# A change to a kernel

A Trainium2 kernel in Tile. Each change is traced through the code before it is run; then its result is given, and at the end why.

## The inputs

From the reference program:

~~~python
D_MODEL = 1024
BATCH = 1
SEQ = 256
DEPTH = 2
N_HEADS_A = 8
HEAD_DIM_A = 64
D_A = N_HEADS_A * HEAD_DIM_A
ATTN_PATTERNS = ((128, 1), (512, 4), (2048, 16))
ATTN_BLOCK = 128
NUM_BUCKETS = 32
MAX_DISTANCE = 2048
N_HEADS_M = 4
HEAD_DIM_M = 128
D_M = N_HEADS_M * HEAD_DIM_M
CONV_K = 4
MLSTM_CHUNK = 128
P_IN = 3 * D_A + 2 * D_M
D_FF = 2816
N_EXPERTS = 8
TOP_K = 2
D_FF_E = 3584
N_DENSE = (DEPTH + 1) // 2
N_MOE = DEPTH // 2
ALPHA = (2.0 * DEPTH) ** 0.25
BETA = (8.0 * DEPTH) ** -0.25
LN_EPS = 1e-5
CONV_CH = D_MODEL // 4
CONV_WIDTH = 31
MOBA_HEADS = 4
MOBA_HEAD_DIM = D_MODEL // 16
MOBA_WIDTH = MOBA_HEADS * MOBA_HEAD_DIM
MOBA_BLOCK = 256
MOBA_TOPK = 3
MOBA_Q_CHUNK = 64
GLA_HEADS = 4
GLA_WIDTH = D_MODEL // 2
GLA_DV = GLA_WIDTH // GLA_HEADS
GLA_DK = GLA_DV // 2
GLA_GATE_RANK = 16
GLA_TAU = 16.0
GLA_CHUNK = 32
MIX_WIDTH = CONV_CH + MOBA_WIDTH + GLA_WIDTH
FFN_CONV_WIDTH = 3
NORM_EPS = 1e-6
NEG_INF = -1e30
COL_A = 2 * CONV_CH
COL_B = 3 * MOBA_WIDTH
def setup_inputs(seed=0):
    out = dict(first_inputs(seed))
    for name, value in second_inputs(seed + 1).items():
        if name != "x":
            out[name + "_2"] = value
    return out
def setup_inputs(seed=0):
    import zlib
    import numpy as np
    out = dict(_drawn_inputs(seed))
    spreads = {}
    factors = {'b_gate': 8.0,
     'conv_b': 2.947,
     'm_norm_g': 6.485,
     'router_b': 7.921,
     'conv_b_2': 2.705,
     'conv_ln_b_2': 6.216,
     'gla_gate_b_2': 2.734,
     'ffn_conv_b_2': 3.057}
    for name, (base, spread) in spreads.items():
        noise = np.random.default_rng([zlib.crc32(name.encode()), seed]).standard_normal(out[name].shape)
        drawn = base * np.exp(spread * noise) if base else spread * noise
        out[name] = __import__('jax').numpy.asarray(drawn.astype(out[name].dtype))
    for name, factor in factors.items():
        out[name] = (out[name] * factor).astype(out[name].dtype)
    return out
~~~

## The kernel

This version passes the check below. Parts that the changes do not touch are left out, as marked.

~~~python
import math
from contextlib import ExitStack
import numpy as np
import concourse.bass as bass
import concourse.tile as tile
from concourse import mybir
F32 = mybir.dt.float32
F32R = mybir.dt.float32r
I32 = mybir.dt.int32
U32 = mybir.dt.uint32
AF = mybir.ActivationFunctionType
OP = mybir.AluOpType
AX = mybir.AxisListType
P = 128
D = 1024
KD = D // P
T = 256
TB = T // P
DEPTH = 2
D_A = 512
H_A, HD_A = 8, 64
H_M, HD_M = 4, 128
N_BUCKETS, MAX_DIST = 32, 2048
PATTERNS = ((128, 1), (512, 4), (2048, 16))
D_FF = 2816
N_E, D_E = 8, 3584
SLOTS = 128
ALPHA = (2.0 * DEPTH) ** 0.25
LN_EPS = 1e-5
NORM_EPS = 1e-6
# ... lines 31 to 37 stand in the diff
        nc = self.nc
        pool = lambda name, **k: ctx.enter_context(tc.tile_pool(name=name, **k))
        self.cp = pool("const", bufs=1)
        self.xp = pool("x", bufs=1)
        self.wp = pool("w", bufs=3)
        self.sp = pool("small", bufs=2)
        self.pm = pool("mm", bufs=4, space=bass.MemoryType.PSUM)
# ... lines 45 to 54 stand in the diff
        nc.vector.memset(self.ones, 1.0)
    def mm(self):
        return self.pm.tile([P, 512], F32, name="mm")
    def tp(self):
        return self.pt.tile([P, 512], F32, name="tp")
    def split(self, hi, lo, src):
        self.nc.scalar.copy(hi, src)
        self.nc.vector.tensor_sub(lo, src, hi.bitcast(F32))
    def weights(self, src, kb, n):
        raw = self.wp.tile([P, WCOLS], F32, name="raw", bufs=4)
        hi = self.wp.tile([P, WCOLS], F32R, name="whi")
        lo = self.wp.tile([P, WCOLS], F32R, name="wlo")
        view = lambda t: t[:, :kb * n].rearrange("p (k n) -> p k n", n=n)
        self.nc.sync.dma_start(view(raw), src.rearrange("(k p) n -> p k n", p=P))
        self.split(hi[:, :kb * n], lo[:, :kb * n], raw[:, :kb * n])
        return view(hi), view(lo)
    def mul3(self, out, lhs, rhs, start, stop):
        mm = self.nc.tensor.matmul
        mm(out, lhs[0], rhs[0], start=start, stop=False)
        mm(out, lhs[0], rhs[1], start=False, stop=False)
        mm(out, lhs[1], rhs[0], start=False, stop=stop)
    def gemm_t(self, w, xT, done, n=256):
        K, N = w.shape
        kb = K // P
        xh, xl = xT
        for c in range(0, N, n):
            wh, wl = self.weights(w[:, c:c + n], kb, n)
            for f in range(0, n // P, 2):
                bank = self.mm().rearrange("p (f t) -> p f t", t=T)
                for j in range(2):
                    s = slice((f + j) * P, (f + j + 1) * P)
                    for k in range(kb):
# ... lines 87 to 109 stand in the diff
        bank = self.tp()
        for j in range(4):
            self.nc.tensor.transpose(bank[:, j * P:(j + 1) * P], src[:, j * P:(j + 1) * P], self.ident)
        v = bank.rearrange("p (j t) -> p j t", t=P)
        t = slice(b * P, (b + 1) * P)
        self.split(xT[0][:, k0:k0 + 4, t], xT[1][:, k0:k0 + 4, t], v)
# ... lines 116 to 120 left out
    def row_bcast(self, pool, name, src, n, tag=None):
        t = pool.tile([P, n], F32, name=name, tag=tag or name)
        self.nc.gpsimd.dma_start(t, bass.AP(tensor=src.tensor, offset=src.offset, ap=[[0, P], [1, n]]))
        return t
    def columns(self, pool, name, rows):
        n = sum(r.shape[0] for r in rows)
        out = pool.tile([P, n], F32, name=name)
        flat = []
        for r in rows:
            flat += [(r, i) for i in range(r.shape[0])]
        for c0 in range(0, n, P):
            part = flat[c0:c0 + P]
            m = len(part)
            raw = self.sp.tile([P, P], F32, name="rows")
            i = 0
            while i < m:
                r, r0 = part[i]
                j = i
                while j < m and part[j][0] is r:
                    j += 1
                self.nc.gpsimd.dma_start(raw[i:j], r[r0:r0 + j - i])
                i = j
            bank = self.tp()
            self.nc.tensor.transpose(bank[:, :m], raw[:m], self.ident[:m, :m])
            self.nc.vector.tensor_copy(out[:, c0:c0 + m], bank[:, :m])
        return out
    def first_xT(self):
        xT = self.new_xT()
        for b in range(TB):
            for k in range(0, KD, 4):
                self.transposed(xT, k, b, self.X[:, b, k * P:(k + 4) * P])
        return xT
    def layer_norm(self, G, B, b, xT=None):
        nc, X = self.nc, self.X
# ... lines 155 to 167 left out
    def rms(self, G, b, out, xT=None):
        nc, X = self.nc, self.X
# ... lines 170 to 173 left out
        for j in range(2):
            s = slice(j * 512, (j + 1) * 512)
            nc.vector.scalar_tensor_tensor(out[:, s], X[:, b, s], rs, G[:, s], op0=OP.mult, op1=OP.mult)
            if xT is not None:
                self.transposed(xT, 4 * j, b, out[:, s])
    def residual(self, ps, b, alpha):
        for j in range(2):
            s = slice(j * 512, (j + 1) * 512)
            if alpha == 1.0:
                self.nc.vector.tensor_add(self.X[:, b, s], self.X[:, b, s], ps[b][j])
# ... lines 184 to 206 stand in the diff
            nc.scalar.copy(self.Tb[:, h:h + 2].rearrange("p h k -> p (h k)"), bank)
    def softmax_head(self, pool, qT, kT, off, blk, bias):
        nc = self.nc
        r = slice(off, off + 64)
# ... lines 211 to 217 stand in the diff
        nc.vector.tensor_reduce(mn[:, 0:1], p[:, 0:128], axis=AX.X, op=OP.min)
        nc.vector.tensor_reduce(mn[:, 1:2], p[:, 128:384], axis=AX.X, op=OP.min)
        return p, mn
# ... lines 221 to 228 stand in the diff
        for j in range(3):
            nc.tensor.transpose(bank[:, j * P:(j + 1) * P], p[:, j * P:(j + 1) * P], self.ident)
        pT = pool.tile([P, 3, P], F32, name="att_pT", bufs=2)
        nc.scalar.copy(pT.rearrange("p j q -> p (j q)"), bank[:, :384])
        return pT
    def dilated(self, pool, qT, kT, v, yT):
        nc = self.nc
        Y = None
        for h in range(H_A):
            blk, off = h // 2, (h % 2) * 64
            p, mn = self.softmax_head(pool, qT, kT, off, blk, self.Tb[:, h])
            den = pool.tile([P, 2], F32, name="att_den", bufs=3)
# ... lines 241 to 243 left out
            nc.vector.tensor_scalar(p[:, 128:384], p[:, 128:384], den[:, 1:2], None, op0=OP.mult)
            pT = self.transpose_p(pool, p)
            if h % 4 == 0:
                Y = self.tp().rearrange("p (b t) -> p b t", t=T)
# ... lines 248 to 250 left out
            nc.tensor.matmul(y[:, 128:256], vh(0), pT[:, 1], start=True, stop=False)
            nc.tensor.matmul(y[:, 128:256], vh(1), pT[:, 2], start=False, stop=True)
# ... lines 253 to 271 stand in the diff
            for j in range(1, 4):
# ... lines 273 to 279 stand in the diff
            dst = vT if s == 2 else qk[:, s]
            for h in range(0, H_M, 2):
                bank = self.tp()
                for j in range(2):
                    src = xm[:, h + j, 3:3 + T] if s == 2 else xc[:, h + j]
                    nc.tensor.matmul(bank[:, j * T:(j + 1) * T], wm[:, s, h + j], src, start=True, stop=True)
                nc.scalar.copy(dst[:, h:h + 2].rearrange("p h t -> p (h t)"), bank)
        v1 = pool.tile([P, TB, H_M, HD_M + 1], F32, name="v1")
        nc.vector.memset(v1[:, :, :, HD_M:], 1.0)
# ... lines 289 to 297 left out
        kt = pool.tile([P, H_M, P], F32, name="kw")
        nc.scalar.copy(kt.rearrange("p h d -> p (h d)"), ktok)
        gp = self.tp()
        for b in range(TB):
            t = slice(b * P, (b + 1) * P)
            for i in range(12):
                src = vT[:, i - 8, t] if i >= 8 else qk[:, i // 4, i % 4, t]
# ... lines 305 to 316 left out
        nc.scalar.activation(er, er, AF.Exp, scale=-1.0)
        nc.scalar.activation(er, er, AF.Ln, bias=1.0)
# ... lines 319 to 327 left out
        nc.scalar.activation(er, er, AF.Exp, scale=-1.0)
# ... lines 329 to 335 left out
        Dx = pool.tile([P, TB, H_M, P], F32, name="t4c")
        for b in range(TB):
            t = slice(b * P, (b + 1) * P)
            bank = self.tp()
            for h in range(H_M):
                o = bank[:, h * P:(h + 1) * P]
                sel = self.sel4[:, h]
# ... lines 343 to 354 left out
        for h in range(0, H_M, 2):
            bank = self.tp()
            for j in range(2):
                nc.tensor.matmul(bank[:, j * 256:j * 256 + HD_M + 1], kt[:, h + j], v1[:, 0, h + j], start=True, stop=True)
            nc.scalar.copy(C[:, h:h + 2], bank.rearrange("p (j e) -> p j e", e=256)[:, :, :HD_M + 1])
        st = pool.tile([P, TB, H_M, P], F32, name="t4a")
        for b in range(TB):
            t = slice(b * P, (b + 1) * P)
            bank = self.tp()
            for h in range(H_M):
# ... lines 365 to 371 stand in the diff
            den = pool.tile([P, H_M], F32, name="m_den", bufs=2)
            mv = pool.tile([P, H_M, 2], F32, name="m_mv", bufs=2)
            for h in range(0, H_M, 2):
                bank = self.tp().rearrange("p (j e) -> p j e", e=256)
                banks.append(bank)
                for j in range(2):
                    o = bank[:, j, :HD_M + 1]
# ... lines 379 to 389 left out
            nc.vector.tensor_mul(var, mv[:, :, 1], den)
            nc.vector.tensor_mul(var, var, den)
            rs = pool.tile([P, H_M], F32, name="m_rs", bufs=2)
            self.rsqrt(rs, var, LN_EPS)
            nc.vector.tensor_mul(rs, rs, den)
            for h in range(H_M):
                nc.vector.tensor_scalar(ym[:, b, h], banks[h // 2][:, h % 2, :HD_M], mv[:, h, 0:1], rs[:, h:h + 1],
                                        op0=OP.subtract, op1=OP.mult)
            y = ym[:, b].rearrange("p h e -> p (h e)")
# ... lines 399 to 441 stand in the diff
                    g = gates[i][:, f:f + 2]
                    nc.vector.tensor_mul(g, g, bank)
                    if i:
                        g0 = gates[0][:, f:f + 2]
                        nc.vector.tensor_add(g0, g0, g)
                        self.split(mT[0][:, f:f + 2], mT[1][:, f:f + 2], g0)
# ... lines 448 to 454 stand in the diff
                self.layer_norm(G, B, b, xT)
        return xT
    def ffn(self, xT):
        nc, a, tc = self.nc, self.a, self.tc
# ... lines 459 to 466 stand in the diff
                self.gemm_t(w13[:, f * P:(f + 2) * P], xT, lambda _, bank: nc.scalar.activation(s, bank, AF.Silu))
                def out(_, bank):
# ... lines 469 to 502 stand in the diff
            nc.vector.max(top, lg)
            ix = pool.tile([P, 8], U32, name="r_ix", bufs=2)
# ... lines 505 to 510 left out
            nc.scalar.activation(e, e, AF.Exp)
# ... lines 512 to 531 left out
        most = pool.tile([1, 8], I32, name="r_most")
# ... lines 533 to 543 left out
        bank = self.tp()
# ... lines 545 to 552 left out
        xg = (pool.tile([P, KD, 2, SLOTS], F32R, name="xgh"), pool.tile([P, KD, 2, SLOTS], F32R, name="xgl"))
# ... lines 554 to 567 left out
    def expert(self, pool, e, pl, plT, xg, gate, hook, alpha):
# ... lines 569 to 576 left out
        hT = []
        def up(c):
            bank = self.mm()
            for k0 in range(0, KD, 4):
                wh, wl = self.weights(w13[k0 * P:(k0 + 4) * P, c:c + 512], 4, 512)
                for k in range(4):
                    kk = k0 + k
# ... lines 584 to 599 left out
        ps = [self.mm(), self.mm()]
        nk = D_E // P
        for k0 in range(0, nk, 2):
            wh, wl = self.weights(w2[k0 * P:(k0 + 2) * P], 2, D)
# ... lines 604 to 609 left out
        for n in range(2):
# ... lines 611 to 614 left out
            nc.scalar.mul(y, ps[n], gs)
            self.split(yh, yl, y)
            for b in range(TB):
                out = self.tp()
                t = slice(b * P, (b + 1) * P)
                nc.tensor.matmul(out, plT[:, j, t], yh, start=True, stop=False)
                nc.tensor.matmul(out, plT[:, j, t], yl, start=False, stop=True)
                if alpha != 1.0:
                    nc.vector.scalar_tensor_tensor(self.X[:, b, s], self.X[:, b, s], alpha, out,
# ... lines 624 to 630 stand in the diff
            state[pair] = pl, plT, self.gather(pool, pl, Xs)
        prepare(0)
        for e in range(N_E):
# ... lines 634 to 649 stand in the diff
                nc.vector.tensor_scalar(rank2, rank, -float(SLOTS), None, op0=OP.add)
# ... lines 651 to 657 stand in the diff
        acc = pool.tile([P, 2, T], F32, name="cf_acc")
        for c in range(2):
            nc.vector.tensor_scalar(acc[:, c], hp[:, c, 0:T], cw(0, c), prm[:, o + c:o + c + 1], op0=OP.mult, op1=OP.add)
# ... lines 661 to 666 stand in the diff
                i = (b * 2 + c) * P
                nc.tensor.transpose(tk[:, i:i + P], acc[:, c, b * P:(b + 1) * P], self.ident)
        xn = pool.tile([P, TB, 2 * P], F32, name="cf_xn")
        for b in range(TB):
            src = tk[:, b * 256:(b + 1) * 256]
            s6 = pool.tile([P, 6], F32, name="cf_s6", bufs=2)
            mv = pool.tile([P, 2], F32, name="cf_mv", bufs=2)
            rs = pool.tile([P, 1], F32, name="cf_rs", bufs=2)
            nc.vector.bn_stats(s6, src)
            nc.vector.bn_aggr(mv, s6)
            self.rsqrt(rs, mv[:, 1:2], LN_EPS)
            nc.vector.tensor_scalar(xn[:, b], src, mv[:, 0:1], rs, op0=OP.subtract, op1=OP.mult)
        bk = self.tp()
        for c in range(2):
# ... lines 681 to 689 stand in the diff
        den = pool.tile([P, 4, TB], F32, name="mb_den")
        O = self.tp().rearrange("p (b h e) -> p b h e", b=TB, h=4)
        for h in range(4):
            p, mn = self.softmax_head(pool, qT, kT, (h % 2) * 64, h // 2, self.causal)
            self.exp_head(p, mn, den[:, h])
# ... lines 695 to 716 left out
        bank = self.tp()
# ... lines 718 to 722 left out
    def gla(self, pool, qk, v, gtok, gw, prm, rg, yT):
        nc = self.nc
        o = 2 * CONV_W
        bank = self.tp()
        for b in range(TB):
            nc.tensor.transpose(bank[:16, b * P:(b + 1) * P], gtok[:, b], self.ident)
        gT = pool.tile([16, T], F32, name="g_gT")
        nc.vector.tensor_copy(gT, bank[:16, :T])
        bank = self.tp()
        for c in range(2):
            nc.tensor.matmul(bank[:, c * T:(c + 1) * T], gw[:, c * P:(c + 1) * P], gT, start=True, stop=True)
        xb = pool.tile([P, 2 * T], F32, name="g_xb")
        for c in range(2):
            nc.scalar.activation(xb[:, c * T:(c + 1) * T], bank[:, c * T:(c + 1) * T], AF.Identity,
# ... lines 737 to 743 stand in the diff
        nc.vector.tensor_tensor_scan(Gc, self.rst32, ax, 0.0, op0=OP.mult, op1=OP.add)
        G3 = Gc.rearrange("p (c i) -> p c i", i=CHUNK)
# ... lines 746 to 748 left out
        nc.scalar.activation(eGf, Gc, AF.Exp, scale=1.0 / 16)
        nc.vector.tensor_sub(ax.rearrange("p (c i) -> p c i", i=CHUNK), G3[:, :, CHUNK - 1:].to_broadcast([P, nch, CHUNK]), G3)
        nc.scalar.activation(Gc, Gc, AF.Exp, scale=-1.0 / 16)
        nc.scalar.activation(ax, ax, AF.Exp, scale=1.0 / 16)
# ... lines 753 to 758 left out
        bank = self.tp()
# ... lines 760 to 768 left out
        for r in range(P // CHUNK):
            rows = slice(r * CHUNK, (r + 1) * CHUNK)
# ... lines 771 to 784 left out
        for hh in range(2):
# ... lines 786 to 809 left out
            for b in range(TB):
                for c in range(2):
                    s = slice((2 * c + hh) * P, (2 * c + hh + 1) * P)
                    i = b * 2 + c
                    nc.vector.scalar_tensor_tensor(yc[:, b, s], O[:, i * P:(i + 1) * P], rs[:, i:i + 1], rg[:, b, s],
                                                   op0=OP.mult, op1=OP.mult)
        for b in range(TB):
# ... lines 817 to 839 stand in the diff
            def conv_in(f, bank):
                if f == 0:
# ... lines 842 to 858 stand in the diff
            ps = self.gemm(w[:, 1792:2304], hT)
# ... lines 860 to 891 stand in the diff
                    c = lambda i: prm[:, i * 44 + f + j:i * 44 + f + j + 1]
                    nc.scalar.activation(y[:, j], bank[:, j], AF.Identity, bias=c(3), scale=c(2))
                    nc.vector.scalar_tensor_tensor(y[:, j, 1:], bank[:, j, :T - 1], c(1), y[:, j, 1:], op0=OP.mult, op1=OP.add)
                    nc.vector.scalar_tensor_tensor(y[:, j, 2:], bank[:, j, :T - 2], c(0), y[:, j, 2:], op0=OP.mult, op1=OP.add)
            for f in range(0, nb, 2):
                s = pool.tile([P, 2, T], F32, name="sil", bufs=2)
                g = pool.tile([P, 2, T], F32, name="gat", bufs=2)
                def up(_, bank):
                    conv(f, bank, s)
                    nc.scalar.activation(s, s, AF.Silu)
                def out(_, bank):
                    conv(nb + f, bank, g)
                    nc.vector.tensor_mul(s, s, g)
# ... lines 905 to 911 stand in the diff
        nc, a = self.nc, self.a
        self.lmask = pool.tile([P, P], F32, name="lmask")
        nc.gpsimd.dma_start(self.lmask, a["c_lmask"])
        self.sel4 = pool.tile([4, 4, P], F32, name="sel4")
        nc.gpsimd.dma_start(self.sel4, a["c_sel4"])
        self.rst128 = pool.tile([4, T], F32, name="rst128")
# ... lines 918 to 925 stand in the diff
        nc.vector.memset(self.rst32, 1.0)
        nc.vector.memset(self.rst32[:, 0:2 * T:CHUNK], 0.0)
        self.gmask = pool.tile([P, 4 * P], U32, name="gmask")
# ... lines 929 to 934 stand in the diff
        self.dram = self.ctx.enter_context(tc.tile_pool(name="dram", bufs=1, space=bass.MemoryType.DRAM))
        def dump():
# ... lines 937 to 970 stand in the diff
            for b in range(TB):
                self.rms(G, b, y[:, b])
                nc.sync.dma_start(o[:, b], y[:, b])
def constants():
    f = np.float32
    ident = np.eye(P, dtype=f)
# ... lines 977 to 986 left out
    hot = np.zeros((N_BUCKETS + 1, 384), f)
    ok = n > 0
    hot[bucket[ok], i[ok]] = 1.0
    hot[N_BUCKETS] = np.where(ok, np.log(np.maximum(n, 1)), -BIG)
# ... lines 991 to 1028 left out
~~~

## The check

Each version is built for the chip and then run in the instruction-level simulator with its race detector on. The run must end, and the outputs must be finite and agree with the reference within bounds. A version can fail by a data race, a semaphore race, a deadlock, NaN or inf, wrong values, a read of memory that it has not written, or a refusal by the build. The simulator fills memory that was never written with NaN and refuses most reads of bytes that still belong to an earlier tile. Tile gives a tile its slot at its first write; tiles of one tag take their slots in the order in which the code first writes them, while other ready work may be reordered; a deadlock over slots is found when the kernel is built.

## Change 1, to the kernel above

~~~diff
--- before.py
+++ after.py
@@ -31,7 +31,7 @@
 CONV_W = 31
 CHUNK = 32
 BIG = 1e30
-WCOLS = 2112
+WCOLS = 2048
 class Net:
     def __init__(self, ctx, tc, a):
         self.tc, self.nc, self.a, self.ctx = tc, tc.nc, a, ctx
@@ -45,10 +45,12 @@
         self.pt = pool("tp", bufs=4, space=bass.MemoryType.PSUM)
         self.X = self.xp.tile([P, TB, D], F32, name="X")
         x = a["x"].rearrange("o (b p) d -> p (o b) d", p=P)
-        for b in range(TB):
-            nc.sync.dma_start(self.X[:, b], x[:, b])
         self.ident = self.cp.tile([P, P], F32, name="ident")
-        nc.sync.dma_start(self.ident, a["c_ident"])
+        nc.gpsimd.dma_start(self.ident, a["c_ident"])
+        for b in range(TB):
+            for j in range(2):
+                s = slice(j * 512, (j + 1) * 512)
+                nc.sync.dma_start(self.X[:, b, s], x[:, b, s])
         self.nhalf = self.cp.tile([P, 8], F32, name="nhalf")
         nc.vector.memset(self.nhalf, -0.5)
         self.ones = self.cp.tile([P, P], F32, name="ones")
@@ -87,23 +89,29 @@
                         self.mul3(bank[:, j], (wh[:, k, s], wl[:, k, s]),
                                   (xh[:, k], xl[:, k]), k == 0, k == kb - 1)
                 done(c // P + f, bank)
-    def gemm(self, w, xT, kb=4, n=512, order=None):
+    def gemm(self, w, xT, kb=4, n=512, order=None, tail=2):
         K, N = w.shape
         xh, xl = xT
         nn = N // n
         ps = [[self.mm()[:, :n] for _ in range(nn)] for _ in range(TB)]
         steps = order or list(range(K // P // kb))
-        for i, k0 in enumerate(steps):
-            wh, wl = self.weights(w[k0 * kb * P:(k0 + 1) * kb * P, :], kb, N)
+        groups = [[i] for i in range(len(steps) - tail)] + [list(range(len(steps) - tail, len(steps)))]
+        for group in groups:
+            ws = [self.weights(w[steps[i] * kb * P:(steps[i] + 1) * kb * P, :], kb, N) for i in group]
             for b in range(TB):
                 t = slice(b * P, (b + 1) * P)
-                for k in range(kb):
-                    kk = k0 * kb + k
-                    for j in range(nn):
-                        s = slice(j * n, (j + 1) * n)
-                        self.mul3(ps[b][j], (xh[:, kk, t], xl[:, kk, t]), (wh[:, k, s], wl[:, k, s]),
-                                  i == 0 and k == 0, i == len(steps) - 1 and k == kb - 1)
+                for i, (wh, wl) in zip(group, ws):
+                    for k in range(kb):
+                        kk = steps[i] * kb + k
+                        for j in range(nn):
+                            s = slice(j * n, (j + 1) * n)
+                            self.mul3(ps[b][j], (xh[:, kk, t], xl[:, kk, t]), (wh[:, k, s], wl[:, k, s]),
+                                      i == 0 and k == 0, i == len(steps) - 1 and k == kb - 1)
         return ps
+    def act(self, *args, **kw):
+        i = self.nc.scalar.activation(*args, **kw)
+        self.last_act = i
+        return i
     def new_xT(self):
         return (self.xp.tile([P, KD, T], F32R, name="xh"), self.xp.tile([P, KD, T], F32R, name="xl"))
     def transposed(self, xT, k0, b, src):
@@ -184,23 +192,26 @@
             else:
                 self.nc.vector.scalar_tensor_tensor(self.X[:, b, s], self.X[:, b, s], alpha, ps[b][j],
                                                     op0=OP.mult, op1=OP.add)
-    def bias_table(self, pool):
+    def bias_rows(self, pool):
         nc, a = self.nc, self.a
         rb = pool.tile([N_BUCKETS + 1, H_A], F32, name="rb")
         nc.vector.memset(rb, 1.0)
         nc.gpsimd.dma_start(rb[:N_BUCKETS], a["rel_bias"])
-        hot = pool.tile([N_BUCKETS + 1, 384], F32, name="hot")
+        hot = pool.tile([N_BUCKETS + 1, 384], F32, name="hot", tag="att_p", bufs=2)
         nc.gpsimd.dma_start(hot, a["c_bucket"])
-        J = pool.tile([P, P], F32, name="J")
+        J = pool.tile([P, P], F32, name="J", tag="att_pT", bufs=2)
         nc.gpsimd.dma_start(J, a["c_flip"])
         bank = self.tp()
         nc.tensor.matmul(bank[:H_A, :384], rb, hot, start=True, stop=True)
-        row = pool.tile([H_A, 384], F32, name="row")
+        row = pool.tile([H_A, 384], F32, name="row", tag="att_p", bufs=2)
         nc.vector.tensor_scalar(row, bank[:H_A, :384], -1.0, None, op0=OP.mult)
         dr = self.dram.tile([H_A, 384], F32, name="rowd")
         nc.gpsimd.dma_start(dr, row)
-        hank = pool.tile([P, H_A, T], F32, name="hank")
+        hank = pool.tile([P, H_A, T], F32, name="hank", tag="gate_a")
         nc.gpsimd.dma_start(hank, bass.AP(tensor=dr.tensor, offset=dr.offset, ap=[[1, P], [384, H_A], [1, T]]))
+        return J, hank
+    def bias_table(self, J, hank):
+        nc = self.nc
         for h in range(0, H_A, 2):
             bank = self.tp()
             nc.tensor.matmul(bank, J, hank[:, h:h + 2].rearrange("p h k -> p (h k)"), start=True, stop=True)
@@ -211,7 +222,7 @@
         S = self.tp()
         nc.tensor.matmul(S[:, 0:128], qT[r, blk, 0:128], kT[r, blk, 0:128], start=True, stop=True)
         nc.tensor.matmul(S[:, 128:384], qT[r, blk, 128:256], kT[r, blk, 0:256], start=True, stop=True)
-        p = pool.tile([P, 384], F32, name="att_p", bufs=3)
+        p = pool.tile([P, 384], F32, name="att_p", bufs=2)
         nc.vector.tensor_add(p[:, 0:128], S[:, 0:128], bias[:, 128:256])
         nc.vector.tensor_add(p[:, 128:384], S[:, 128:384], bias)
         mn = pool.tile([P, 2], F32, name="att_mn", bufs=3)
@@ -221,8 +232,8 @@
     def exp_head(self, p, mn, den):
         nc = self.nc
         nc.scalar.activation(p[:, 0:128], p[:, 0:128], AF.Exp, bias=mn[:, 0:1], scale=-1.0, accum_out=den[:, 0:1])
-        nc.scalar.activation(p[:, 128:384], p[:, 128:384], AF.Exp, bias=mn[:, 1:2], scale=-1.0,
-                             accum_out=den[:, 1:2])
+        self.last_exp = nc.scalar.activation(p[:, 128:384], p[:, 128:384], AF.Exp, bias=mn[:, 1:2], scale=-1.0,
+                                             accum_out=den[:, 1:2])
     def transpose_p(self, pool, p):
         nc = self.nc
         bank = self.tp()
@@ -253,19 +264,12 @@
             if h % 4 == 3:
                 s = slice(blk - 1, blk + 1)
                 self.split(yT[0][:, s], yT[1][:, s], Y)
-    def mlstm(self, pool, l, xm, prm, zg):
-        nc, a = self.nc, self.a
+    def mlstm(self, pool, par, xm, zg):
+        nc = self.nc
         scale = HD_M ** -0.5
+        prm = par["prm"]
         cw = lambda j, h: prm[:, 16 + j * 4 + h:17 + j * 4 + h]
-        wm = pool.tile([P, 3, H_M, P], F32, name="wm")
-        for s in range(2):
-            nc.gpsimd.dma_start(wm[:, s], a["w_qk_m"][l, s].rearrange("h d e -> d h e"))
-        nc.gpsimd.dma_start(wm[:, 2], a["w_v_m"][l].rearrange("h d e -> d h e"))
-        wif = pool.tile([P, 12, 8], F32, name="wif")
-        nc.gpsimd.dma_start(wif, a["w_if"][l].rearrange("(b p) e -> p b e", p=P))
-        bif = pool.tile([P, 8], F32, name="bif")
-        bsrc = a["b_if"][l]
-        nc.gpsimd.dma_start(bif, bass.AP(tensor=bsrc.tensor, offset=bsrc.offset, ap=[[0, P], [1, 8]]))
+        wm, wif, bif = par["wm"], par["wif"], par["bif"]
         xc = pool.tile([P, H_M, T], F32, name="t4a")
         for h in range(H_M):
             nc.vector.tensor_scalar(xc[:, h], xm[:, h, 0:T], cw(0, h), prm[:, 32 + h:33 + h], op0=OP.mult, op1=OP.add)
@@ -273,7 +277,11 @@
                 nc.vector.scalar_tensor_tensor(xc[:, h], xm[:, h, j:j + T], cw(j, h), xc[:, h],
                                                op0=OP.mult, op1=OP.add)
         xcf = xc.rearrange("p h t -> p (h t)")
-        nc.scalar.activation(xcf, xcf, AF.Silu)
+        sg = pool.tile([P, H_M * T], F32, name="sg", tag="t4b")
+        last = self.act(sg, xcf, AF.Sigmoid)
+        nc.vector.tensor_mul(xcf, xcf, sg)
+        with self.tc.issue_after(last.ins):
+            nc.scalar.preload_act_table_set("natural_log_exp_and_others")
         qk = pool.tile([P, 2, H_M, T], F32, name="mqk")
         vT = pool.tile([P, H_M, T], F32, name="vT", tag="t4b")
         for s in range(3):
@@ -365,7 +373,7 @@
                 nc.tensor.matmul(bank[:, h * P:(h + 1) * P], qk[:, 1, h, t], qk[:, 0, h, t], start=True, stop=True)
             nc.vector.scalar_tensor_tensor(st[:, b].rearrange("p h t -> p (h t)"), bank, scale,
                                            Dx[:, b].rearrange("p h t -> p (h t)"), op0=OP.mult, op1=OP.mult)
-        ym = pool.tile([P, TB, H_M, HD_M], F32, name="ym", tag="wm")
+        ym = pool.tile([P, TB, H_M, HD_M], F32, name="ym")
         yT = (pool.tile([P, 4, T], F32R, name="ymh", tag="xm"), pool.tile([P, 4, T], F32R, name="yml", tag="t4b"))
         for b in range(TB):
             banks = []
@@ -399,43 +407,64 @@
             nc.vector.tensor_mul(y, y, zg[:, b])
             self.transposed(yT, 0, b, y)
         return yT
-    def mixer(self, l, xT):
+    def mixer_params(self, l):
+        nc, a, pool = self.nc, self.a, self.b1p
+        rows = lambda t: t.rearrange("(r c) -> r c", c=P)
+        par = {"prm": self.columns(pool, "prm", [rows(a["b_gate"][l]),
+                                                 a["conv_w"][l].rearrange("j (b c) -> (j b) c", c=P),
+                                                 rows(a["conv_b"][l])])}
+        wm = par["wm"] = pool.tile([P, 3, H_M, P], F32, name="wm")
+        for s in range(2):
+            nc.gpsimd.dma_start(wm[:, s], a["w_qk_m"][l, s].rearrange("h d e -> d h e"))
+        nc.gpsimd.dma_start(wm[:, 2], a["w_v_m"][l].rearrange("h d e -> d h e"))
+        wif = par["wif"] = pool.tile([P, 12, 8], F32, name="wif")
+        nc.gpsimd.dma_start(wif, a["w_if"][l].rearrange("(b p) e -> p b e", p=P))
+        par["bif"] = self.row_bcast(pool, "bif", a["b_if"][l], 8)
+        return par
+    def mixer(self, l, xT, par):
         nc, a, tc = self.nc, self.a, self.tc
         w_in = a["w_in"][l]
-        rows = lambda t: t.rearrange("(r c) -> r c", c=P)
+        if par is None:
+            par = self.mixer_params(l)
+        prm = par["prm"]
         with tc.tile_pool(name=f"mix{l}", bufs=1) as pool:
-            prm = self.columns(pool, "prm", [rows(a["b_gate"][l]),
-                                             a["conv_w"][l].rearrange("j (b c) -> (j b) c", c=P),
-                                             rows(a["conv_b"][l])])
+            zg = pool.tile([P, TB, D_A], F32, name="zg")
+            mg = self.row_bcast(pool, "m_g", a["m_norm_g"][l], D_A, tag="t4c")
+            ps = self.gemm(w_in[:, 2048:2560], xT)
+            for b in range(TB):
+                self.act(zg[:, b], ps[b][0], AF.Sigmoid)
+                nc.vector.tensor_mul(zg[:, b], zg[:, b], mg)
             xm = pool.tile([P, H_M, 3 + T], F32, name="xm")
             nc.vector.memset(xm[:, :, 0:3], 0.0)
             self.gemm_t(w_in[:, 1536:2048], xT,
                         lambda f, bank: nc.scalar.copy(xm[:, f:f + 2, 3:3 + T], bank))
+            if l == 0:
+                J, hank = self.bias_rows(pool)
             qT = pool.tile([P, 4, T], F32, name="a_q")
             kT = pool.tile([P, 4, T], F32, name="a_k")
             v = pool.tile([P, TB, D_A], F32, name="a_v")
-            zg = pool.tile([P, TB, D_A], F32, name="zg")
-            mg = self.row_bcast(pool, "m_g", a["m_norm_g"][l], D_A, tag="t4c")
             yaT = (pool.tile([P, 4, T], F32R, name="yah"), pool.tile([P, 4, T], F32R, name="yal"))
-            ps = self.gemm(w_in[:, 2048:2560], xT)
-            for b in range(TB):
-                nc.scalar.activation(zg[:, b], ps[b][0], AF.Sigmoid)
-                nc.vector.tensor_mul(zg[:, b], zg[:, b], mg)
-            ymT = self.mlstm(pool, l, xm, prm, zg)
+            ymT = self.mlstm(pool, par, xm, zg)
             self.gemm_t(w_in[:, 0:512], xT, lambda f, bank: nc.scalar.mul(qT[:, f:f + 2], bank, -(HD_A ** -0.5)))
             self.gemm_t(w_in[:, 512:1024], xT, lambda f, bank: nc.scalar.copy(kT[:, f:f + 2], bank))
             ps = self.gemm(w_in[:, 1024:1536], xT)
             for b in range(TB):
                 nc.scalar.copy(v[:, b], ps[b][0])
+            if l == 0:
+                self.bias_table(J, hank)
             self.dilated(pool, qT, kT, v, yaT)
             gates = (pool.tile([P, 8, T], F32, name="gate_a"), pool.tile([P, 8, T], F32, name="gate_m", tag="mqk"))
             def gate_out(f, bank):
                 for j in range(2):
-                    nc.scalar.activation(gates[f // 8][:, f % 8 + j], bank[:, j], AF.Sigmoid,
+                    nc.scalar.activation(gates[f // 8][:, f % 8 + j], bank[:, j], AF.Identity,
                                          bias=prm[:, f + j:f + j + 1])
             self.gemm_t(a["w_gate"][l], xT, gate_out)
             G = self.row_bcast(pool, "G", a["ln_g"][l, 0], D, tag="a_q")
             B = self.row_bcast(pool, "B", a["ln_b"][l, 0], D, tag="a_k")
+            with tc.issue_after(self.last_exp.ins):
+                for g in gates:
+                    for f in range(0, 8, 4):
+                        nc.scalar.activation(g[:, f:f + 4], g[:, f:f + 4], AF.Sigmoid)
             mT = self.new_xT()
             def branch(i):
                 def out(f, bank):
@@ -448,7 +477,7 @@
                 return out
             self.gemm_t(a["w_br_a"][l], yaT, branch(0), n=512)
             self.gemm_t(a["w_br_m"][l], ymT, branch(1), n=512)
-            ps = self.gemm(a["w_o"][l], mT, kb=2)
+            ps = self.gemm(a["w_o"][l], mT, kb=2, tail=3)
             xT = self.new_xT()
             for b in range(TB):
                 self.residual(ps, b, ALPHA)
@@ -459,8 +488,6 @@
         w13 = a["ffn_w13"][0]
         nb = D_FF // P
         with tc.tile_pool(name="ffn", bufs=1) as pool:
-            G = self.row_bcast(pool, "G", a["ln_g"][0, 1], D)
-            B = self.row_bcast(pool, "B", a["ln_b"][0, 1], D)
             hT = (pool.tile([P, nb, T], F32R, name="hh"), pool.tile([P, nb, T], F32R, name="hl"))
             for f in range(0, nb, 2):
                 s = pool.tile([P, 2, T], F32, name="sil", bufs=2)
@@ -469,34 +496,43 @@
                     nc.vector.tensor_mul(s, s, bank)
                     self.split(hT[0][:, f:f + 2], hT[1][:, f:f + 2], s)
                 self.gemm_t(w13[:, D_FF + f * P:D_FF + (f + 2) * P], xT, out)
-            ps = self.gemm(a["ffn_w2"][0], hT, kb=2)
+            G = self.row_bcast(pool, "G", a["ln_g"][0, 1], D)
+            B = self.row_bcast(pool, "B", a["ln_b"][0, 1], D)
+            ps = self.gemm(a["ffn_w2"][0], hT, kb=2, tail=3)
             xT = self.new_xT()
             for b in range(TB):
                 self.residual(ps, b, ALPHA)
                 self.layer_norm(G, B, b, xT)
         return xT
+    def router_params(self):
+        nc, a = self.nc, self.a
+        self.rw = self.cp.tile([P, KD, N_E], F32, name="rw8")
+        nc.gpsimd.dma_start(self.rw, a["router_w"][0].rearrange("(k p) e -> p k e", p=P))
+        self.rb8 = self.row_bcast(self.cp, "rb8", a["router_b"][0], N_E)
+        self.strict = self.cp.tile([P, P], F32, name="strict")
+        nc.gpsimd.dma_start(self.strict, a["c_strict"])
+        self.iota = self.cp.tile([P, SLOTS], F32, name="iota")
+        nc.gpsimd.dma_start(self.iota, a["c_iota"])
     def router(self, pool, xT):
-        nc, a = self.nc, self.a
-        raw = pool.tile([P, KD, N_E], F32, name="rw")
-        nc.gpsimd.dma_start(raw, a["router_w"][0].rearrange("(k p) e -> p k e", p=P))
-        rwh = pool.tile([P, KD, N_E], F32R, name="rwh")
-        rwl = pool.tile([P, KD, N_E], F32R, name="rwl")
-        self.split(rwh, rwl, raw)
-        rb = pool.tile([P, N_E], F32, name="rb8")
-        src = a["router_b"][0]
-        nc.gpsimd.dma_start(rb, bass.AP(tensor=src.tensor, offset=src.offset, ap=[[0, P], [1, N_E]]))
-        strict = pool.tile([P, P], F32, name="strict")
-        nc.gpsimd.dma_start(strict, a["c_strict"])
-        iota = pool.tile([P, SLOTS], F32, name="iota")
-        nc.gpsimd.dma_start(iota, a["c_iota"])
+        nc = self.nc
+        raw = pool.tile([P, KD, P], F32, name="rw", tag="xgl")
+        nc.vector.memset(raw, 0.0)
+        nc.vector.tensor_copy(raw[:, :, :N_E], self.rw)
+        rw2 = pool.tile([P, 2, KD, P], F32R, name="rw2", tag="xgh")
+        self.split(rw2[:, 0], rw2[:, 1], raw)
+        rb, strict, iota = self.rb8, self.strict, self.iota
+        lT = self.tp()
+        for k in range(KD):
+            self.mul3(lT[:, :T], (rw2[:, 0, k], rw2[:, 1, k]), (xT[0][:, k], xT[1][:, k]), k == 0, k == KD - 1)
+        lTs = pool.tile([N_E, T], F32, name="r_lT")
+        nc.vector.tensor_copy(lTs, lT[:N_E, :T])
         gate = pool.tile([P, TB, N_E], F32, name="r_gate")
         sel = pool.tile([P, TB, N_E], F32, name="r_sel")
         rank = pool.tile([P, TB, N_E], F32, name="r_rank")
         for b in range(TB):
             t = slice(b * P, (b + 1) * P)
             lp = self.tp()
-            for k in range(KD):
-                self.mul3(lp[:, :N_E], (xT[0][:, k, t], xT[1][:, k, t]), (rwh[:, k], rwl[:, k]), k == 0, k == KD - 1)
+            nc.tensor.transpose(lp[:, :N_E], lTs[:, t], self.ident[:N_E, :N_E])
             lg = pool.tile([P, N_E], F32, name="r_lg", bufs=2)
             nc.vector.tensor_add(lg, lp[:, :N_E], rb)
             top = pool.tile([P, 8], F32, name="r_top", bufs=2)
@@ -624,7 +660,7 @@
                                                    op0=OP.mult, op1=OP.add)
                 else:
                     nc.vector.tensor_add(self.X[:, b, s], self.X[:, b, s], out)
-    def experts(self, pool, Xs, gate, sel, rank, iota, alpha):
+    def experts(self, pool, Xs, gate, sel, rank, iota, alpha, later=None):
         state = {}
         def prepare(pair):
             pl, plT = self.place(pool, pair, sel, rank, iota)
@@ -634,16 +670,20 @@
             pl, plT, xg = state[e // 2]
             nxt = (lambda: prepare(e // 2 + 1)) if e % 2 and e + 1 < N_E else None
             self.expert(pool, e, pl, plT, xg, gate, nxt, alpha if e == 0 else 1.0)
+            if e == 1 and later:
+                later()
     def moe(self, xT):
         nc, a, tc = self.nc, self.a, self.tc
         with tc.tile_pool(name="moe", bufs=1) as pool:
+            gate, sel, rank, iota, most = self.router(pool, xT)
+            Xs = [t.rearrange("p k t -> p (k t)").rearrange("p (b d) -> p b d", d=D) for t in self.new_xT()]
+            for b in range(TB):
+                self.split(Xs[0][:, b], Xs[1][:, b], self.X[:, b])
+            def later():
+                self.block2_consts()
+            self.experts(pool, Xs, gate, sel, rank, iota, ALPHA, later)
             G = self.row_bcast(pool, "G", a["ln_g"][1, 1], D)
             B = self.row_bcast(pool, "B", a["ln_b"][1, 1], D)
-            gate, sel, rank, iota, most = self.router(pool, xT)
-            Xs = [t.rearrange("p k t -> p (k t)").rearrange("p (b d) -> p b d", d=D) for t in self.new_xT()]
-            for b in range(TB):
-                self.split(Xs[0][:, b], Xs[1][:, b], self.X[:, b])
-            self.experts(pool, Xs, gate, sel, rank, iota, ALPHA)
             n = nc.values_load(most[0:1, 0:1], min_val=0, max_val=T)
             with tc.If(n > SLOTS):
                 rank2 = pool.tile([P, TB, N_E], F32, name="r_rank2")
@@ -651,7 +691,7 @@
                 self.experts(pool, Xs, gate, sel, rank2, iota, 1.0)
             for b in range(TB):
                 self.layer_norm(G, B, b)
-    def conformer(self, pool, l, hp, prm, yT):
+    def conformer_conv(self, pool, hp, prm):
         nc = self.nc
         cw = lambda j, c: prm[:, 2 * j + c:2 * j + c + 1]
         o = 2 * CONV_W
@@ -661,6 +701,10 @@
         for j in range(1, CONV_W):
             for c in range(2):
                 nc.vector.scalar_tensor_tensor(acc[:, c], hp[:, c, j:j + T], cw(j, c), acc[:, c], op0=OP.mult, op1=OP.add)
+        return acc
+    def conformer_norm(self, pool, acc, prm, yT):
+        nc = self.nc
+        o = 2 * CONV_W
         tk = self.tp()
         for b in range(TB):
             for c in range(2):
@@ -681,9 +725,10 @@
             for b in range(TB):
                 i = (c * TB + b) * P
                 nc.tensor.transpose(bk[:, i:i + P], xn[:, b, c * P:(c + 1) * P], self.ident)
-        for c in range(2):
-            nc.scalar.activation(acc[:, c], bk[:, c * T:(c + 1) * T], AF.Silu, bias=prm[:, o + 6 + c:o + 7 + c],
-                                 scale=prm[:, o + 4 + c:o + 5 + c])
+        with self.tc.issue_after(self.last_exp.ins):
+            for c in range(2):
+                nc.scalar.activation(acc[:, c], bk[:, c * T:(c + 1) * T], AF.Silu, bias=prm[:, o + 6 + c:o + 7 + c],
+                                     scale=prm[:, o + 4 + c:o + 5 + c])
         self.split(yT[0][:, 0:2], yT[1][:, 0:2], acc)
     def moba(self, pool, qT, kT, v, g, yT):
         nc = self.nc
@@ -737,7 +782,9 @@
                                  bias=prm[:, o + 2 + c:o + 3 + c])
         ax = pool.tile([P, 2 * T], F32, name="g_ax")
         nc.vector.scalar_tensor_tensor(ax, xb, -1.0, xb, op0=OP.mult, op1=OP.max)
-        nc.scalar.activation(ax, ax, AF.Exp, scale=-1.0)
+        with self.tc.issue_after(self.last_act.ins):
+            nc.scalar.preload_act_table_set("natural_log_exp_and_others")
+            nc.scalar.activation(ax, ax, AF.Exp, scale=-1.0)
         nc.scalar.activation(ax, ax, AF.Ln, bias=1.0)
         nc.vector.scalar_tensor_tensor(ax, xb, 0.0, ax, op0=OP.min, op1=OP.subtract)
         Gc = xb
@@ -817,23 +864,25 @@
             self.transposed(yT, 4, b, yc[:, b])
     def mixer2(self, l):
         nc, a, tc = self.nc, self.a, self.tc
-        rows = lambda t: t.rearrange("(r c) -> r c", c=P)
+        prm = self.par2[l][0]
+        G, mg, gg, gw = self.gains
         w = a["w_in_2"][l]
         with tc.tile_pool(name=f"mix2{l}", bufs=1) as pool:
-            prm = self.columns(pool, "prm", [a["conv_w_2"][l].rearrange("j (b c) -> (j b) c", c=P),
-                                             rows(a["conv_b_2"][l]), rows(a["gla_gate_b_2"][l]),
-                                             rows(a["conv_ln_g_2"][l]), rows(a["conv_ln_b_2"][l])])
-            bc = lambda name, src, n: self.row_bcast(pool, name, src, n)
-            G = bc("G", a["norm_mix_g_2"][l], D)
-            mg = bc("mb_g", a["moba_out_g_2"][l], 256)
-            gg = bc("gl_g", a["gla_out_g_2"][l], 512)
-            gw = pool.tile([16, 256], F32, name="gl_gw")
-            nc.gpsimd.dma_start(gw, a["gla_gate_w_2"][l])
             hT = self.new_xT()
             hn = pool.tile([P, TB, D], F32, name="hn", tag="g_S")
             for b in range(TB):
                 self.rms(G, b, hn[:, b], hT)
             yT = (pool.tile([P, KD, T], F32R, name="yh"), pool.tile([P, KD, T], F32R, name="yl"))
+            gtok = pool.tile([P, TB, 16], F32, name="gtok")
+            rg = pool.tile([P, TB, 512], F32, name="rg")
+            ps = self.gemm(w[:, 2304:2832], hT, kb=2, n=264, tail=3)
+            for b in range(TB):
+                nc.scalar.copy(gtok[:, b], ps[b][0][:, 0:16])
+                self.act(rg[:, b, 0:248], ps[b][0][:, 16:264], AF.Sigmoid)
+                self.act(rg[:, b, 248:512], ps[b][1], AF.Sigmoid)
+                nc.vector.tensor_mul(rg[:, b, 0:248], rg[:, b, 0:248], ps[b][0][:, 16:264])
+                nc.vector.tensor_mul(rg[:, b, 248:512], rg[:, b, 248:512], ps[b][1])
+                nc.vector.tensor_mul(rg[:, b], rg[:, b], gg)
             hp = pool.tile([P, 2, CONV_W - 1 + T], F32, name="hp")
             nc.vector.memset(hp[:, :, 0:CONV_W - 1], 0.0)
             hv = hp[:, :, CONV_W - 1:]
@@ -842,17 +891,9 @@
                     nc.scalar.copy(hv, bank)
                 else:
                     sg = pool.tile([P, 2, T], F32, name="sg")
-                    nc.scalar.activation(sg, bank, AF.Sigmoid)
+                    self.act(sg, bank, AF.Sigmoid)
                     nc.vector.tensor_mul(hv, hv, sg)
-            gtok = pool.tile([P, TB, 16], F32, name="gtok")
-            rg = pool.tile([P, TB, 512], F32, name="rg")
-            ps = self.gemm(w[:, 2304:2832], hT, n=264)
-            for b in range(TB):
-                nc.scalar.copy(gtok[:, b], ps[b][0][:, 0:16])
-            for b in range(TB):
-                nc.scalar.activation(rg[:, b, 0:248], ps[b][0][:, 16:264], AF.Silu)
-                nc.scalar.activation(rg[:, b, 248:512], ps[b][1], AF.Silu)
-                nc.vector.tensor_mul(rg[:, b], rg[:, b], gg)
+            self.gemm_t(w[:, 0:512], hT, conv_in)
             qk = pool.tile([P, 2, 2, T], F32, name="g_qk")
             self.gemm_t(w[:, 1280:1792], hT, lambda f, bank: nc.scalar.copy(qk[:, f // 2], bank))
             vg = pool.tile([P, TB, 512], F32, name="g_v")
@@ -860,32 +901,36 @@
             for b in range(TB):
                 nc.scalar.copy(vg[:, b], ps[b][0])
             self.gla(pool, qk, vg, gtok, gw, prm, rg, yT)
-            self.gemm_t(w[:, 0:512], hT, conv_in)
-            self.conformer(pool, l, hp, prm, yT)
+            cy = self.conformer_conv(pool, hp, prm)
             qT = pool.tile([P, 2, T], F32, name="b_q")
             kT = pool.tile([P, 2, T], F32, name="b_k")
             self.gemm_t(w[:, 512:768], hT, lambda f, bank: nc.scalar.mul(qT, bank, -0.125))
             self.gemm_t(w[:, 768:1024], hT, lambda f, bank: nc.scalar.copy(kT, bank))
             vb = pool.tile([P, TB, 256], F32, name="b_v")
-            ps = self.gemm(w[:, 1024:1280], hT, kb=8, n=256)
+            ps = self.gemm(w[:, 1024:1280], hT, kb=8, n=256, tail=1)
             for b in range(TB):
                 nc.scalar.copy(vb[:, b], ps[b][0])
             self.moba(pool, qT, kT, vb, mg, yT)
-            ps = self.gemm(a["w_out_2"][l], yT, kb=2, order=[1, 0, 2, 3])
+            self.conformer_norm(pool, cy, prm, yT)
+            self.gains = None
+            G = self.row_bcast(self.b2p, "G", a["norm_ffn_g_2"][l], D)
+            ps = self.gemm(a["w_out_2"][l], yT, kb=2, order=[1, 2, 3, 0], tail=3)
             for b in range(TB):
                 self.residual(ps, b, 1.0)
+        self.gain = G
     def ffn2(self, l):
         nc, a, tc = self.nc, self.a, self.tc
+        G = self.gain
         nb = D_FF // P
+        prm = self.par2[l][1]
         w = a["ffn_w_up_2"][l]
         with tc.tile_pool(name=f"ffn2{l}", bufs=1) as pool:
-            prm = self.columns(pool, "prm", [a["ffn_conv_w_2"][l].rearrange("j (b c) -> (j b) c", c=P),
-                                             a["ffn_conv_b_2"][l].rearrange("(r c) -> r c", c=P)])
-            G = self.row_bcast(pool, "G", a["norm_ffn_g_2"][l], D)
             hT = self.new_xT()
             hn = pool.tile([P, TB, D], F32, name="hn")
             for b in range(TB):
                 self.rms(G, b, hn[:, b], hT)
+            if l + 1 < DEPTH:
+                self.next_gains(l + 1)
             uT = (pool.tile([P, nb, T], F32R, name="hh"), pool.tile([P, nb, T], F32R, name="hl"))
             def conv(f, bank, y):
                 for j in range(2):
@@ -905,7 +950,7 @@
                     self.split(uT[0][:, f:f + 2], uT[1][:, f:f + 2], s)
                 self.gemm_t(w[:, f * P:(f + 2) * P], hT, up)
                 self.gemm_t(w[:, D_FF + f * P:D_FF + (f + 2) * P], hT, out)
-            ps = self.gemm(a["ffn_w_down_2"][l], uT, kb=2)
+            ps = self.gemm(a["ffn_w_down_2"][l], uT, kb=2, tail=3)
             for b in range(TB):
                 self.residual(ps, b, 1.0)
     def block1_consts(self, pool):
@@ -918,8 +963,8 @@
         nc.vector.memset(self.rst128, 1.0)
         nc.vector.memset(self.rst128[:, 0:T:P], 0.0)
         self.Tb = pool.tile([P, H_A, T], F32, name="Tb")
-    def block2_consts(self, pool):
-        nc, a = self.nc, self.a
+    def block2_consts(self):
+        nc, a, pool = self.nc, self.a, self.b2p
         self.causal = pool.tile([P, T], F32, name="causal")
         nc.gpsimd.dma_start(self.causal, a["c_causal"])
         self.rst32 = pool.tile([P, 2 * T], F32, name="rst32")
@@ -929,6 +974,23 @@
         nc.gpsimd.dma_start(self.gmask, a["c_gmask"])
         self.attn = pool.tile([P, TB, 4 * P], F32, name="attn")
         nc.vector.memset(self.attn, 0.0)
+        rows = lambda t: t.rearrange("(r c) -> r c", c=P)
+        taps = lambda t: t.rearrange("j (b c) -> (j b) c", c=P)
+        self.par2 = []
+        for l in range(DEPTH):
+            self.par2.append((
+                self.columns(pool, f"pm{l}", [taps(a["conv_w_2"][l]), rows(a["conv_b_2"][l]),
+                                              rows(a["gla_gate_b_2"][l]), rows(a["conv_ln_g_2"][l]),
+                                              rows(a["conv_ln_b_2"][l])]),
+                self.columns(pool, f"pf{l}", [taps(a["ffn_conv_w_2"][l]), rows(a["ffn_conv_b_2"][l])])))
+        self.next_gains(0)
+    def next_gains(self, l):
+        a, pool = self.a, self.b2p
+        bc = lambda name, src, n: self.row_bcast(pool, name, src, n)
+        gw = pool.tile([16, 256], F32, name="gl_gw")
+        self.nc.gpsimd.dma_start(gw, a["gla_gate_w_2"][l])
+        self.gains = (bc("G", a["norm_mix_g_2"][l], D), bc("mb_g", a["moba_out_g_2"][l], 256),
+                      bc("gl_g", a["gla_out_g_2"][l], 512), gw)
     def run(self, out, stop=None, start=0):
         nc, tc = self.nc, self.tc
         o = out.rearrange("o (b p) d -> p (o b) d", p=P)
@@ -937,34 +999,28 @@
             for b in range(TB):
                 nc.sync.dma_start(o[:, b], self.X[:, b])
         with tc.tile_pool(name="b1", bufs=1) as pool:
+            self.b1p = pool
+            xT = self.first_xT()
+            par = self.mixer_params(0)
             self.block1_consts(pool)
-            with tc.tile_pool(name="tb", bufs=1) as tmp:
-                self.bias_table(tmp)
-            xT = self.first_xT()
-            xT = self.mixer(0, xT)
+            xT = self.mixer(0, xT, par)
             if stop == 1:
                 return dump()
+            par = self.mixer_params(1)
+            self.router_params()
             xT = self.ffn(xT)
             if stop == 2:
                 return dump()
-            xT = self.mixer(1, xT)
+            xT = self.mixer(1, xT, par)
             if stop == 3:
                 return dump()
-        self.moe(xT)
-        if stop == 4:
-            return dump()
-        self.block2(dump, o, stop)
-    def block2(self, dump, o, stop):
-        nc, tc = self.nc, self.tc
-        with tc.tile_pool(name="b2", bufs=1) as pool:
-            self.block2_consts(pool)
+        with tc.tile_pool(name="b2", bufs=1) as self.b2p:
+            self.moe(xT)
+            if stop == 4:
+                return dump()
             for l in range(DEPTH):
                 self.mixer2(l)
-                if stop == 5 + 2 * l:
-                    return dump()
                 self.ffn2(l)
-                if stop == 6 + 2 * l:
-                    return dump()
         with tc.tile_pool(name="fin", bufs=1) as pool:
             G = self.row_bcast(pool, "G", self.a["final_g_2"], D)
             y = pool.tile([P, TB, D], F32, name="y_out")
~~~

### Trace

1. Hunks in order.
 - `WCOLS` 2112 to 2048; X loads split into four; ident load moved to gpsimd.
 - `gemm` groups its last `tail` steps; `act` added.
 - Bias table split into `bias_rows`/`bias_table`, with tags att_p, att_pT, gate_a; `att_p` bufs 3 to 2; `last_exp`.
 - `mlstm`: params from `par`, Silu as sigmoid times x, `sg` in t4b, table preload, `ym` loses tag wm.
 - `mixer`: reordered; gates get Identity, then a late Sigmoid.
 - `ffn`: G and B later. Router: padded router weights in xgl/xgh, transposed logits. `experts`: `later`.
 - Conformer split in two; `gla` gets `issue_after`; `mixer2`/`ffn2` take params from b2; `run` reordered.

2. Does every `weights` call fit 2048 columns? `gemm` kb=4, N=512: 2048. kb=2, N=1024: 2048. The 528-wide one is now kb=2: 1056. kb=8, n=256: 2048. `gemm_t` with K=1024: 8*256; branch K=512, n=512: 4*512. Experts: 4*512 and 2*1024. All fit.

3. Can `gemm` deadlock on slots? With tail=3, `ws` holds three hi/lo pairs before any matmul of the group, and `whi`/`wlo` have bufs=3. The first group's slot is released by its matmuls, which precede the list in code. Each `raw` is freed by its own split, 4 slots. A fourth pair is never demanded before the b loop. w_o: 4 steps, groups [0],[1,2,3]. ffn_w2: 22/2=11 steps, eight singles then [8,9,10]. K=1024, kb=4: [0,1]. K=1024, kb=8, tail=1: [0]. No trip needs four.

4. Are start and stop still right with b outside? For b=0, `i == 0 and k == 0` comes first and `i == len(steps)-1 and k == kb-1` last. Each ps[b][j] is a separate one-bank tile (at most 2*2=4 of 4), so start clears no other group. When the first group is a single step, b=1 gets its own start there. Order [1,2,3,0] covers blocks 2..7 and 0,1, so all of yT contributes.

5. Bias tags. att_p gets hot, then row, then the p tiles. hot is freed by the matmul and row by the DMA to dr. J holds one att_pT slot until `bias_table`, called before `dilated`, so `transpose_p` can proceed. hank holds gate_a; the gates tile comes after `dilated`. The hank pattern reaches 127+255=382 of 384. Tb is written by `bias_table` before `dilated` reads it. `self.dram` is made before. Two att_p slots: a head's p is finished by its transpose before a third p is needed. Closed.

6. t4b: `sg` is last read by the multiply, `vT` first written at s=2, then yml later. Could sg block vT? Its readers precede it. x*sigmoid(x) equals Silu. t4c: mg ends with the zg multiplies before Dx. `ym` has its own 4096 bytes now.

7. The late Sigmoid: `gate_out` writes Identity with bias, then each half-tile takes Sigmoid in place, and `branch` reads g after in program order. Does the NoSync edge to `last_exp` close a cycle? `last_exp` is h=7 of `dilated`, earlier in code, and depends on no gate. In `gla`, `last_act` is the sigmoid of `conv_in`, also earlier. `conformer_norm` follows `moba`, so `last_exp` exists there. The tables: per the Trainium skill's ScalarE page, a missing function is normally prevented by a load the back end inserts, so the preloads touch speed only.

8. Params. `mixer_params(0)` runs in b1 after ident and `b1p` are set. `mixer_params(1)` comes after mixer 0, so prm and wm have lost their readers. `mixer` uses `par["prm"]`, `wm`, `wif`, `bif`, all written under those names. `mlstm` drops `a` and `l`; lines left out could name them, which is not shown.

9. Router. raw [P,8,128] is zeroed, then 8 columns copied. lhs is [128,128], rhs [128,256], out lT[:, :256]: logits transposed, with zero rows 8..127. lTs [8,256] is transposed with ident[:8,:8] into lp[:, :8], same values as before. raw and rw2 are read before `gather` writes xgl and xgh, so bufs=1 does not cycle. Xs takes the xT slots after the logits. rw8, rb8, strict and iota are loaded in `router_params` before ffn.

10. b2. `later` fires once, at e==1 of the first `experts`, outside the If. It creates causal, rst32, gmask, attn, par2 and gains, none read before `mixer2`. `columns` for pf: 176 rows in chunks 128 and 48. Are new tags in an outer pool legal while moe is open? Tag "rows" of `small` was already first made inside mix. G slot: norm_mix G is last read by `rms`, then norm_ffn G; `ffn2` reads it, then `next_gains(1)` rewrites; mb_g, gl_g and gw lost their readers in `mixer2`. No circular wait.

11. `mixer2` order. gtok and rg are written before `gla`. hp is filled by `conv_in` before `conformer_conv`. cf_acc now lives through `moba`; were a `moba` tile to share its tag, a cycle would arise, but lines 695 to 716 are not shown. rg: columns 0:248 from bank 0 [16:264], 248:512 from bank 1 (264), sum 512. ACT and DVE read the same bank; tile dependencies serialise the pair. `moba` uses O plus S plus a transpose bank: three of four.

12. Space in mix0. xp 24576, wp 10*8192=81920, visible const 2368, b1 about 18400. Mix: nine tiles of 4096, xm 4144, att 6144, gates 16384, v1 4128, kw 2048, ym 4096, C 2064, about 75900. Total near 203200 against about 208 KiB. The tiles left out must fit about 9.6 KB; those visible by name (den, mv) are small.

13. Weighing. No certain fault is met. The riskiest new access is cf_acc and the weight triples held longer; the latter closes on bufs=3, the former on nothing printed that reuses its tag. Remaining doubt is space and omitted lines. The forecast is that the version passes.

Verdict before the run: it passes the check (chance of passing: 77 in 100).

### Result

The version passed the check.

## Why change 1 passed

A near version deadlocked:

~~~text
DeadlockException: Deadlock detected!
Tile G_21543 (needed by I-21544, InstDMACopy from kernel.py::131) is waiting for a slot of tag 'G' (without tag= or offset=, a tile's tag is its name) of pool 'b2' (bufs=1); all of that tag's slots are held by G_7634.
Tile gl_gw_21724 (needed by I-21725, InstDMACopy from kernel.py::991) is waiting for a slot of tag 'gl_gw' (without tag= or offset=, a tile's tag is its name) of pool 'b2' (bufs=1); all of that tag's slots are held by gl_gw_7632.
[cut]
~~~

From that version to this one:

~~~diff
--- before.py
+++ after.py
@@ -683,6 +683,6 @@
                 self.block2_consts()
             self.experts(pool, Xs, gate, sel, rank, iota, ALPHA, later)
-            G = self.row_bcast(pool, "G", a["ln_g"][1, 1], D, tag="xgh")
-            B = self.row_bcast(pool, "B", a["ln_b"][1, 1], D, tag="xgl")
+            G = self.row_bcast(pool, "G", a["ln_g"][1, 1], D)
+            B = self.row_bcast(pool, "B", a["ln_b"][1, 1], D)
             n = nc.values_load(most[0:1, 0:1], min_val=0, max_val=T)
             with tc.If(n > SLOTS):
~~~

The easiest place to break is `moe`, where `G` and `B` now come after the first `self.experts(...)`. A second `self.experts(pool, Xs, gate, sel, rank2, iota, 1.0)` stands under `tc.If(n > SLOTS)`. It is built whatever `n` turns out to be. It calls `gather`, which writes new tiles named `xgh` and `xgl`. The last readers of `G` and `B` are in `self.layer_norm(G, B, b)`, after that block.

Here `self.row_bcast(pool, "G", a["ln_g"][1, 1], D)` passes no tag, so G and B have slots of their own. `xgh` and `xgl` are free for the second gather.

The near version put them on `tag="xgh"` and `tag="xgl"`, in a pool with bufs=1. Each slot then waits for a `layer_norm` that follows the If, while the gather inside the If waits for the slot. That ring follows from the code and the settled slot rule.

The printed part of the message names only tags `G` and `gl_gw` of pool `b2`, held by G_7634 and gl_gw_7632. Likely these are later victims: the first gains, whose readers in `mixer2` come after the stuck `moe`. The root entry is likely in the cut part. Only the two lines differ, and this version runs with the same `b2` tags.

On a chip. No chip run of this version is shown, and a pass in the simulator leaves that open.

The trace in hindsight. The forecast was right, but no step decided it. Step 1 omits the move of G and B in `moe`, and step 9 closes xgh/xgl only for the router ("raw and rw2 are read before `gather` writes"), not for the gather under the If.

Step 10's precedent, "Tag "rows" of `small` was already first made inside mix", is true of the kernel before the change; in this version `mixer_params(0)` makes it first, inside `b1` and before `mix0` opens. Its `b2` G reasoning holds and covers the tags the message names.

Step 11 left cf_acc open and step 12 left space open, both on left-out lines. The pass settles both, and step 8's doubt about `a` and `l`.

To carry over. When a tile is moved after a helper call or put on the helper's tag, check every later call of that helper, one under `tc.If` included, against the tile's last reader; with bufs=1 a shared tag closes a ring if that last reader must wait for such a call.
